# A change to a kernel

A Trainium2 kernel in Tile. Each change is traced through the code before it is run; then its result is given, and at the end why.

## The inputs

From the reference program:

~~~python
D_MODEL = 1024
BATCH = 1
SEQ = 128
DEPTH = 2
DEC_BATCH = 1
DEC_SEQ = 512
PAST_LEN = 128
GRID_W = 64
N_EVEN = (DEPTH + 1) // 2
N_ODD = DEPTH // 2
NA_HEADS = 8
NA_HEAD_DIM = 64
NA_WIDTH = NA_HEADS * NA_HEAD_DIM
NA_ROWS_MAX = 8
NA_COLS = 16
RPB_ROWS = 2 * NA_ROWS_MAX - 1
RPB_COLS = 2 * NA_COLS - 1
LRU_WIDTH = 512
LRU_BLOCKS = 8
LRU_BLOCK = LRU_WIDTH // LRU_BLOCKS
LRU_C = 8.0
CONV_WIDTH = 4
CONV_PAD_L = 2
CONV_PAD_R = 1
DIFF_HEADS = 8
DIFF_HEAD_DIM = 64
DIFF_WIDTH = DIFF_HEADS * 2 * DIFF_HEAD_DIM
EVEN_IN = 4 * NA_WIDTH + 2 * LRU_WIDTH
EVEN_OUT = NA_WIDTH + LRU_WIDTH
ODD_IN = 4 * DIFF_WIDTH
ROPE_BASE = 10000.0
Q_BLOCK = 128
EPS = 1e-6
NEG_INF = -1e30
kernel_name = 'hybrid_natten_rglru_diffattn_prefix_step'
~~~

The reference program's inputs, by name, type and shape:

~~~text
x_prompt: float32 [1, 128, 1024]
x_sample: float32 [1, 512, 1024]
c: float32 [1, 1024]
cache_na_k: float32 [1, 1, 128, 8, 64]
cache_na_v: float32 [1, 1, 128, 8, 64]
state_lru: float32 [1, 1, 2, 512]
cache_diff_k: float32 [1, 1, 128, 8, 128]
cache_diff_v: float32 [1, 1, 128, 8, 128]
c_ctx: float32 [1024]
e_norm: float32 [1, 1024]
e_ada_w: float32 [1, 1024, 3072]
e_ada_b: float32 [1, 3072]
e_w_in: float32 [1, 1024, 3072]
e_rpb: float32 [1, 8, 15, 31]
e_conv_w: float32 [1, 4, 512]
e_conv_b: float32 [1, 512]
e_lru_wa: float32 [1, 2, 8, 64, 64]
e_lru_ba: float32 [1, 2, 512]
e_lru_wx: float32 [1, 2, 8, 64, 64]
e_lru_bx: float32 [1, 2, 512]
e_lru_lam: float32 [1, 2, 512]
e_w_out: float32 [1, 1024, 1024]
o_norm: float32 [1, 1024]
o_ada_w: float32 [1, 1024, 3072]
o_ada_b: float32 [1, 3072]
o_w_in: float32 [1, 1024, 4096]
o_lq1: float32 [1, 64]
o_lk1: float32 [1, 64]
o_lq2: float32 [1, 64]
o_lk2: float32 [1, 64]
o_sub_g: float32 [1, 128]
o_w_out: float32 [1, 1024, 1024]
final_norm: float32 [1024]
~~~

## The kernel

This version passes the check below. Parts that the changes do not touch are left out, as marked.

~~~python
import heapq
import math
from contextlib import ExitStack
import numpy as np
import concourse.bass as bass
import concourse.tile as tile
from concourse import mybir
F32 = mybir.dt.float32
F32R = mybir.dt.float32r
BF16 = mybir.dt.bfloat16
AF = mybir.ActivationFunctionType
ALU = mybir.AluOpType
AX = mybir.AxisListType
PSUM = bass.MemoryType.PSUM
DRAM = bass.MemoryType.DRAM
D = 1024
KT = 8
LAT = 512
CTX = 128
TOK = LAT + CTX
HALF = TOK // 2
NB = LAT - HALF
XL = LAT + CTX + 4
CO = LAT + 4
EPS = 1e-6
NEG = -1e30
LAM_INIT = 0.8 - 0.6 * math.exp(-0.3)
KINDS = (0, 1, 1, 2)
# ... lines 29 to 35 stand in the diff
    V, S, G, PE, SP = nc.vector, nc.scalar, nc.gpsimd, nc.tensor, nc.sync
    A, B = slice(0, 64), slice(64, 128)
    ROWS = (A, B)
    def sbuf(stack, name, **kw):
        return stack.enter_context(tc.tile_pool(name=name, bufs=1, reuse_waits="tile", **kw))
    class Psum:
        def __init__(self, stack, name, **bufs):
            self.pools = {
                tag: stack.enter_context(tc.tile_pool(name=f"{name}_{tag}", bufs=n, space=PSUM, reuse_waits="tile"))
                for tag, n in bufs.items()
            }
        def __call__(self, tag, name, shape=(128, 512)):
            return self.pools[tag].tile(list(shape), F32, tag=tag, name=name)
    const = ctx.enter_context(tc.tile_pool(name="const", bufs=1))
    main = ctx.enter_context(tc.tile_pool(name="main", bufs=1))
    wp = ctx.enter_context(tc.tile_pool(name="wp", bufs=3))
    dram = ctx.enter_context(tc.tile_pool(name="dram", bufs=1, space=DRAM))
    spill = dram.tile([5, 128, D], F32, tag="spill", name="spill")
    spill2 = dram.tile([5, 128, D], F32, tag="spill2", name="spill2")
    def cload(name, shape, eng=G):
        t = const.tile(list(shape), F32, tag=name, name=name)
        eng.dma_start(t, I[name])
        return t
    def split(hi, lo, src, lag=0.0, eng=V):
        S.copy(hi, src)
        after(lag, lambda: eng.tensor_tensor(lo, src, hi.bitcast(F32), ALU.subtract))
    class Weights:
# ... lines 63 to 66 left out
        def add(self, src, shape, name, pool=None, bufs=None):
            self.todo.append((src, shape, name, pool or wp, bufs))
            return len(self.todo) - 1
        def load(self, n):
            while self.loaded <= min(n, len(self.todo) - 1, self.done + 1):
                src, shape, name, _, _ = self.todo[self.loaded]
                st = wp.tile(list(shape), F32, tag="wst", name=name + "_st", bufs=2)
# ... lines 74 to 76 left out
        def split(self, n, lag=0.0):
            while self.done <= min(n, len(self.todo) - 1) and self.done != self.hold:
                self.load(self.done)
                src, shape, name, pool, bufs = self.todo[self.done]
                pool = self.pools.get(pool, pool) if isinstance(pool, str) else pool
                if callable(pool):
                    hi, lo = pool()
                else:
                    hi = pool.tile(list(shape), F32R, tag="whi", name=name + "_hi", bufs=bufs)
                    lo = pool.tile(list(shape), F32R, tag="wlo", name=name + "_lo", bufs=bufs)
                st = self.staged.pop(self.done)
                eng = G if name.rstrip("0123456789") in POOL.get(self.phase, ()) else V
                for c in range(2) if self.done == 0 else (slice(None),):
                    split(hi[:, c], lo[:, c], st[:, c], lag, eng)
                self.ready[self.done] = (hi, lo)
                self.done += 1
                self.load(self.done + 1)
        def get(self, n):
            self.split(n)
            return self.ready[n]
        def ahead(self, n):
            z = self.phase
            self.split(n + 1, LAGS[z][0])
            after(LAGS[z][1], lambda: self.split(n + 2, LAGS[z][0]))
    W = Weights()
    clock = {"now": None, "side": [], "n": 0}
    def at(pos, fn):
        clock["n"] += 1
        heapq.heappush(clock["side"], (pos, clock["n"], fn))
    def after(lag, fn):
        if clock["now"] is None or not lag:
            fn()
        else:
            at(clock["now"] + lag, fn)
    def run(fill, side=()):
        clock["now"] = 0.0
        for pos, fn in side:
            at(pos, fn)
        q = clock["side"]
        for cost, fn in fill:
# ... lines 117 to 120 left out
        while q:
            clock["now"], _, fn = heapq.heappop(q)
# ... lines 123 to 146 left out
    S.activation(th, cvec, AF.Tanh, scale=0.5)
    sc = const.tile([128, KT, 32], F32, tag="csilu", name="csilu")
    V.scalar_tensor_tensor(sc, th, 1.0, cvec, ALU.add, ALU.mult)
# ... lines 150 to 155 left out
    def lru_consts():
        ops = [
            lambda: V.tensor_scalar_mul(lb, lb, 0.5),
            lambda: S.activation(u0, lam, AF.Abs),
            lambda: S.activation(u0, u0, AF.Exp, scale=-1.0),
# ... lines 161 to 169 left out
        return ops + [
            lambda: V.scalar_tensor_tensor(u2, u2, 2.0, u0, ALU.mult, ALU.mult),
            lambda: V.tensor_tensor(u3, u3, u2, ALU.add),
# ... lines 173 to 175 left out
    hT_hi = main.tile([128, KT, TOK], F32R, tag="hT_hi", name="hT_hi")
    hT_lo = main.tile([128, KT, TOK], F32R, tag="hT_lo", name="hT_lo")
    oT = main.tile([128, KT, TOK], F32, tag="oT", name="oT")
    def rms(xt, pool, name):
        junk = pool.tile([128, D], BF16, tag="junk", name="junk" + name)
        ssq = pool.tile([128, 1], F32, tag="ssq", name="ssq" + name, bufs=4)
        S.activation(junk, xt, AF.Square, accum_out=ssq)
        v = pool.tile([128, 1], F32, tag="var", name="var" + name, bufs=4)
        V.tensor_scalar(v, ssq, 1.0 / D, EPS, ALU.mult, ALU.add)
        r = pool.tile([128, 1], F32, tag="rstd", name="rstd" + name, bufs=4)
        G.tensor_tensor(r, v, mhalf, ALU.pow)
# ... lines 187 to 190 left out
    wv_id = [W.add(I["e_wv"][q], [128, 2, 512], f"wv{q}") for q in range(4)]
    xn = []
    def ada_load(L, j, pool, bufs):
        sts = []
        for q in range(2):
            st = pool.tile([128, 4, 256], F32, tag="ast", name=f"ast{L}{j}{q}", bufs=bufs)
            SP.dma_start(st, I[f"{L}_ada_w"][j, q])
            sts.append(st)
        return sts
    def ada_mod(L, j, sts):
# ... lines 201 to 206 left out
        S.copy(msb, pa[:, 0:256])
        return msb
    def ada_fin(L, j, msb, pre=None):
# ... lines 210 to 217 left out
        V.tensor_scalar(M[:, j, 0:2], p2[:, 0:2], adab[L][:, 2 * j : 2 * j + 1], None, ALU.add)
        V.tensor_scalar(M[:, j, 2:4], p2[:, 2:4], adab[L][:, 2 * j + 1 : 2 * j + 2], normg[L][:, j : j + 1], ALU.add, ALU.mult)
        return p2
    ast = {0: ada_load("e", 0, zp, 6)}
    for t in range(5):
        xt = zp.tile([128, D], F32, tag=f"x{t}", name=f"x{t}")
        SP.dma_start(xt, xsrc[t])
        xn.append(xt)
# ... lines 226 to 238 left out
    def warm(n):
        for _ in range(n):
            PE.matmul(vps[3][:, 0:128], ident, ident, start=True, stop=True)
    def e0_h(j):
# ... lines 243 to 246 left out
        hf = zp.tile([128, TOK], F32, tag="hf", name=f"hf{j}", bufs=2)
# ... lines 248 to 251 left out
        S.activation(hf[:, 0:LAT], tp, AF.Identity, bias=M[:, j, 0:1], scale=M[:, j, 2:3])
        if j == 0:
            V.tensor_scalar_mul(xn[4], xn[4], r)
            split(hT_hi[:, j, 0:LAT], hT_lo[:, j, 0:LAT], hf[:, 0:LAT])
            W.split(0)
            tr4(tq)
        V.tensor_scalar(hf[:, LAT:TOK], tq[:, 128:256], M[:, j, 3:4], M[:, j, 1:2], ALU.mult, ALU.add)
        if j == 0:
            warm(3)
        c = slice(0 if j else LAT, TOK)
        split(hT_hi[:, j, c], hT_lo[:, j, c], hf[:, c])
        for eng, eT, hT in ((G, hE_hi, hT_hi), (V, hE_lo, hT_lo)):
            eng.tensor_copy(eT[:, j].rearrange("p (a b) -> p a b", b=64),
                            hT[:, j, 0:LAT].rearrange("p (a b) -> p a b", b=64)[:, 0:8:7, :])
    def e0_v(j, tiles):
        wh, wl = W.get(wv_id[j // 2])
        wh, wl = wh[:, j % 2], wl[:, j % 2]
        for t in tiles:
            if t == 3:
                ah, al = hE_hi[:, j], hE_lo[:, j]
            else:
                sl = slice(64 + 128 * t, 192 + 128 * t) if t < 3 else slice(LAT, TOK)
# ... lines 274 to 279 left out
    convw = cload("conv", [128, 4, 5])
    lb = cload("lru_b", [128, 16])
    st0 = cload("lru_s", [128, 8])
    for j in range(KT):
        if j % 2 == 0:
            W.load(j // 2 + 1)
        if j + 4 < KT:
            ast[j + 4] = ada_load("e", j + 4, zp, 6)
        if j and j + 1 < KT:
            e0_h(j + 1)
        if j and j + 2 < KT:
            msb[j + 2] = ada_mod("e", j + 2, ast.pop(j + 2))
        if j % 2 == 1 and j + 1 < KT:
            W.split(j // 2 + 1)
        if j:
            e0_v(j, (0, 1, 2, 4, 3))
        else:
            e0_v(0, (0, 1, 2))
            msb[1] = ada_mod("e", 1, ast.pop(1))
            e0_v(0, (4, 3))
            e0_h(1)
            msb[2] = ada_mod("e", 2, ast.pop(2))
    def wcol(wname, idx, name):
        return W.add(I[wname][idx], [128, KT, 128], name)
    wid = {"q0": wcol("e_w", 0, "q0"), "k0": wcol("e_w", 4, "k0")}
    for i in range(4):
        wid[f"ga{i}"] = wcol("e_w", 8 + i, f"ga{i}")
        if i < 3:
# ... lines 308 to 314 stand in the diff
        if kind == "oa":
            woa.append([W.add(I["e_wo"][i, q], [128, 2, 512], f"woea{i}{q}") for q in range(2)])
        else:
            wid[f"{kind}{i}"] = wcol("e_w", (12 if kind == "xb" else 16) + i, f"{kind}{i}")
    wob = [[W.add(I["e_wo"][half, 2 + q], [128, 2, 512], f"woeb{half}{q}", *(("op", 2) if half else ())) for q in range(2)] for half in range(2)]
    W.hold = wob[1][0]
    W.ahead(3)
    for t in range(4):
        src = vps[t].rearrange("p (h d) -> p h d", d=64)
        S.copy(Vhl[t][:, :, 0:64], src)
        V.tensor_tensor(Vhl[t][:, :, 64:128], src, Vhl[t][:, :, 0:64].bitcast(F32), ALU.subtract)
    S.copy(Vc, vps[4])
    SP.dma_start(O["na_v"], Vc)
    e0.close()
    e1 = ExitStack()
    ep = sbuf(e1, "e1")
    ps = Psum(e1, "e1", pj=3, s=2, t=2, o=1)
    def proj(n, name, evac):
        cur = {}
        def task(hb, kt):
            if kt == 0:
                cur["ps"] = ps("pj", f"{name}_{hb}")
            wh, wl = W.get(n)
            c = slice(HALF * hb, HALF * hb + HALF)
            mm3(cur["ps"][:, 0:HALF], wh[:, kt], wl[:, kt], hT_hi[:, kt, c], hT_lo[:, kt, c], kt == 0, kt == KT - 1)
            if hb == 0 and kt == 1:
                W.ahead(n)
            if kt == KT - 1:
                evac(hb, cur["ps"])
        return [(0.41, lambda hb=hb, kt=kt: task(hb, kt)) for hb in range(2) for kt in range(KT)]
    def proj_raw(pool, n, name, scale, tag, done):
        st = {}
        def evac(hb, pp):
            if hb == 0:
                st["raw"] = pool.tile([128, LAT], F32, tag=tag, name="raw" + name, bufs=1)
                S.activation(st["raw"][:, 0:HALF], pp[:, 0:HALF], AF.Copy, scale=scale)
            else:
                st["cx"] = pool.tile([128, CTX], F32, tag=tag + "c", name="rawc" + name, bufs=2)
                S.activation(st["raw"][:, HALF:LAT], pp[:, 0:NB], AF.Copy, scale=scale)
                S.activation(st["cx"], pp[:, NB:HALF], AF.Copy, scale=scale)
                done(st["raw"], st["cx"])
        return proj(n, name, evac)
    def proj_silu(pool, n, name, done, out=None, tag="sgt"):
        st = {"sg": out}
        def evac(hb, pp):
            if hb == 0 and out is None:
                st["sg"] = pool.tile([128, TOK], F32, tag="sg", name="sg" + name, bufs=2)
            t = pool.tile([128, HALF], F32, tag=tag, name=f"sgt{name}{hb}")
            S.activation(t, pp[:, 0:HALF], AF.Tanh, scale=0.5)
            V.scalar_tensor_tensor(st["sg"][:, HALF * hb : HALF * hb + HALF], t, 1.0, pp[:, 0:HALF], ALU.add, ALU.mult)
            if hb == 1:
                done(st["sg"])
        return proj(n, name, evac)
    def stack_q(Q, r, lag=0.0):
        S.copy(Q[A, 0], r[A])
        S.copy(Q[B, 1], r[B])
        V.tensor_tensor(Q[B, 0], r[A], Q[A, 0].bitcast(F32), ALU.subtract)
        V.tensor_tensor(Q[A, 1], r[B], Q[B, 1].bitcast(F32), ALU.subtract)
    def stack_k(KH, KL, r):
        S.copy(KH[A, 0], r[A])
        S.copy(KH[B, 1], r[B])
# ... lines 376 to 379 left out
    def low_keys(pool, name, n):
        tiles = [pool.tile([128, 2, n], F32R, tag=f"{name}{b}", name=f"{name}{b}") for b in range(2)]
        for kl in tiles:
            G.memset(kl[B, 0, 0:LAT].bitcast(F32), 0.0)
            G.memset(kl[A, 1, 0:LAT].bitcast(F32), 0.0)
        return tiles
    def ctx_scores(pool, qc, kc, name, banks):
# ... lines 387 to 391 left out
        def rest():
            for a in range(2):
                V.tensor_reduce(nm[:, a : a + 1], banks[a], AX.X, ALU.max, negate=True)
                S.activation(p[:, a], banks[a], AF.Exp, bias=nm[:, a : a + 1], accum_out=rs[:, a : a + 1])
        return p, rs, rest
    def store_k(pool, kc, name, dst, tp):
        PE.transpose(tp, kc, ident)
        def rest():
            kr = pool.tile([128, 128], F32, tag="kr", name="kr" + name, bufs=1)
            S.copy(kr, tp)
            SP.dma_start(dst, kr)
        return rest
    def load_r(pool, tag, name, shape):
        st = pool.tile(list(shape), F32, tag=tag, name=name + "_st")
        SP.dma_start(st, I[name])
        t = const.tile(list(shape), F32R, tag=name, name=name)
        return t, lambda: G.tensor_copy(t, st)
    cst = ep.tile([128, 4, 256], F32, tag="ast", name="cst_k", bufs=2)
    SP.dma_start(cst, I["na_ckT"].rearrange("p (a b) -> p a b", b=256))
    cst2 = ep.tile([128, 8, 64], F32, tag="otmp", name="cst_v", bufs=2)
    SP.dma_start(cst2, I["na_cv"].rearrange("p (h d) -> p h d", d=64))
    CKH = ep.tile([128, 8, 128], F32R, tag="CKH", name="CKH")
    CKL = ep.tile([128, 8, 128], F32R, tag="CKL", name="CKL")
    def caches():
        split(CKH[:].rearrange("p a b -> p (a b)"), CKL[:].rearrange("p a b -> p (a b)"), cst[:].rearrange("p a b -> p (a b)"))
        S.copy(Vhl[4][:, :, 0:64], cst2)
# ... lines 418 to 422 left out
    KLs = low_keys(ep, "KL", LAT)
    Tms = []
    for n in range(2):
        Tm = ep.tile([128, 3, 384], F32, tag=f"Tm{n}", name=f"Tm{n}")
        G.memset(Tm[:, :, 256:384], 0.0)
        G.memset(Tm[:, 0, 64:128], NEG)
        G.memset(Tm[:, 2, 128:192], NEG)
        Tms.append(Tm)
    def biases(h):
        rb = ep.tile([128, 8, 48], F32, tag="rb", name=f"rb{h}", bufs=1)
        SP.dma_start(rb, I["rpb"][h])
        Tm = Tms[h % 2]
        for kind, d0, jj, n, mask in (
            (0, 0, 8, 8, "low"), (0, 16, 16, 8, ""), (0, 24, 24, 8, "high"), (1, 0, 0, 16, "low"), (1, 16, 16, 16, "high"),
            (2, 0, 0, 8, "low"), (2, 8, 8, 8, ""), (2, 24, 16, 8, "high"),
        ):
            src = rb[:, :, jj + 8 : jj + 8 + n].rearrange("p r j -> p j r")
            dst = Tm[:, kind, 8 * d0 : 8 * (d0 + n)].rearrange("p (j r) -> p j r", r=8)
            if mask == "low":
                G.affine_select(dst, src, pattern=[[8, n], [0, 8]], compare_op=ALU.is_ge, fill=NEG,
                                base=8 * jj + 7, channel_multiplier=-1)
            elif mask == "high":
                G.affine_select(dst, src, pattern=[[-8, n], [0, 8]], compare_op=ALU.is_ge, fill=NEG,
                                base=120 - 8 * jj, channel_multiplier=1)
            else:
                G.tensor_copy(dst, src)
    pair = {}
    def na_head(i, a, pos):
        h = 2 * i + a
        rows = ROWS[a]
        st = {"P": [], "rs": [], "T": {}}
        def score(t):
# ... lines 455 to 461 left out
            p = ep.tile([128, 384], F32, tag="P", name=f"P{h}{t}", bufs=6)
            nm = ep.tile([128, 1], F32, tag="nm", name=f"nm{h}{t}", bufs=4)
            rs = ep.tile([128, 1], F32, tag="rs", name=f"rs{h}{t}", bufs=4)
            V.tensor_tensor_reduce(p, sp[:, 0:384], Tms[h % 2][:, KINDS[t], :], -1.0, 3.0e38, ALU.add, ALU.min, nm)
            S.activation(p, p, AF.Exp, bias=nm, scale=-1.0, accum_out=rs)
            st["P"].append(p)
            st["rs"].append(rs)
            if t:
                norm(t - 1)
        def norm(t):
            V.reciprocal(st["rs"][t], st["rs"][t])
            V.tensor_scalar_mul(st["P"][t], st["P"][t], st["rs"][t])
        def trans(gi):
            P = st["P"]
            if gi == 0:
                blocks = [P[0][:, 128:256], P[1][:, 0:128], P[1][:, 128:256], P[2][:, 0:128]]
            elif gi == 1:
                blocks = [P[t][:, 256:384] for t in range(4)]
            else:
                blocks = [P[2][:, 128:256], P[3][:, 0:128], P[0][:, 0:128], P[3][:, 128:256]]
            tp = ps("t", f"pt{h}{gi}")
            for n, b in enumerate(blocks):
                PE.transpose(tp[:, 128 * n : 128 * n + 128], b, ident)
            ph = ep.tile([128, 512], F32R, tag="PTh", name=f"PTh{h}{gi}", bufs=2)
            pl = ep.tile([128, 512], F32R, tag="PTl", name=f"PTl{h}{gi}", bufs=2)
            split(ph[:], pl[:], tp[:], 0.0)
            st["T"][gi] = (ph, pl)
        def pv(gi):
# ... lines 490 to 497 left out
            for g in order:
# ... lines 499 to 506 left out
                for vt, dst, c in parts:
                    for x, pp in enumerate((ph, pl)):
                        mv = pp[:, c].rearrange("p (a b) -> p a b", b=128) if vt == 3 else pp[:, c]
                        PE.matmul(dst, Vhl[vt][:, h, :], mv, start=(vt == 4 and x == 0), stop=(vt == 3 and x == 1))
        def fin():
            ob, sg = st["o"], pair[i]["sg"]
            tmp = ep.tile([128, 512], F32, tag="otmp", name=f"otmp{h}", bufs=2)
            S.copy(tmp[rows], ob[64:128])
            V.tensor_tensor(tmp[rows], ob[0:64], tmp[rows], ALU.add)
            V.scalar_tensor_tensor(oT[rows, i, 0:LAT], tmp[rows], 0.5, sg[rows, 0:LAT], ALU.mult, ALU.mult)
# ... lines 517 to 521 left out
    def na_ctx(i, pos):
        st = {}
        def c1():
            st["p"], st["rs"], rest = ctx_scores(ep, pair[i]["qc"], pair[i]["kc"], f"e{i}", [ps("s", f"cs{i}{a}")[:, 0:128] for a in range(2)])
            rest()
        def c2():
            store_k(ep, pair[i]["kc"], f"e{i}", O["na_k"][:, 128 * i : 128 * i + 128], ps("t", f"ktpe{i}")[:, 0:128])()
# ... lines 529 to 531 left out
        def c3():
# ... lines 533 to 535 left out
            st["pT"] = ep.tile([128, 256], F32, tag="cpT", name=f"cpT{i}")
            S.copy(st["pT"], tp[:, 0:256])
        def c4():
# ... lines 539 to 543 left out
            V.scalar_tensor_tensor(oT[:, i, LAT:TOK], po[:, 0:128], 0.5, pair[i]["sg"][:, LAT:TOK], ALU.mult, ALU.mult)
        return [(pos, c1), (pos + 2.65, c2), (pos + 3.8, c3), (pos + 7.15, c4)]
    def q_done(i):
        def f(r, cx):
            pair.setdefault(i, {})["Q"] = Q2 = ep.tile([128, 2, LAT], F32R, tag="Q", name=f"Q{i}", bufs=2)
            after(0.6, lambda: stack_q(Q2, r))
            pair[i]["qc"] = cx
        return f
    def k_done(i):
        def f(r, cx):
            pair[i]["KH"] = KH = ep.tile([128, 2, LAT], F32R, tag="KH", name=f"KH{i}", bufs=2)
            pair[i]["KL"] = KL = KLs[i % 2]
            after(2.4, lambda: stack_k(KH, KL, r))
            pair[i]["kc"] = cx
        return f
    def q_fill(i):
        return proj_raw(ep, wid[f"q{i}"], f"q{i}", 0.125, "rq", q_done(i))
    def k_fill(i):
        return proj_raw(ep, wid[f"k{i}"], f"k{i}", 1.0, "rk", k_done(i))
    ada_st = {}
    def ada_fill(j):
        def a():
            ada_st["m"] = ada_mod("o", j, ada_st.pop(j))
            if j + 1 < KT:
# ... lines 568 to 581 stand in the diff
            ja, jb = 4, 10
            jb = max(ja, jb)
            f += g[16 * n : 16 * n + ja] + a0 + g[16 * n + ja : 16 * n + jb] + a1 + g[16 * n + jb : 16 * n + 16]
        start = now + 5.6
        side += [(start, lambda h=2 * i + 1: biases(h))]
        side += na_head(i, 0, start) + na_head(i, 1, start + 8.65)
        side += na_ctx(i, start + 5.2)
        if i < 3:
            side += [(start + 9.0, lambda h=2 * i + 2: biases(h))]
        now += sum(c for c, _ in f)
        fill += f
    run(fill, side)
    e1.close()
    ev.close()
    eg = ExitStack()
    gp = sbuf(eg, "eg")
    gate = gp.tile([128, 2, D], F32, tag="gate", name="gate_e")
# ... lines 599 to 611 stand in the diff
        SP.dma_start(st, I["lru_w"][i])
        hi = lp.tile([128, 4, 128], F32R, tag="lwh", name=f"lwh{i}", bufs=2)
# ... lines 614 to 636 stand in the diff
        if g == 0:
            st["thr"] = lp.tile([128, 2, XL], F32, tag="thr", name=f"thr{i}", bufs=2)
            st["thi"] = lp.tile([128, 2, XL], F32, tag="thi", name=f"thi{i}", bufs=2)
        gh, gl = lw[i]
        pp = ps("g", f"g{i}{g}", (128, 2, 512))
        for hb in range(2):
            c = slice(HX * hb, HX * hb + HX)
            mm3(pp[:, hb, 0:HX], gh[:, g], gl[:, g], st["xh"][:, c], st["xl"][:, c], True, True)
        dst = st["thi"] if q else st["thr"]
        S.activation(dst[:, d].rearrange("p (a n) -> p a n", a=2), pp[:, :, 0:HX], AF.Tanh, scale=0.5,
                     bias=lb[:, 4 * i + g : 4 * i + g + 1])
    def lru_a(i):
        st = lru_st[i]
        thr, thi, xc = st["thr"], st["thi"], st["xc"]
        st["aa"] = aa = lp.tile([128, 2, XL], F32, tag="aa", name=f"aa{i}", bufs=2)
        st["ss"] = ss = lp.tile([128, 2, XL], F32, tag="ss", name=f"ss{i}")
        for d in range(2):
            k = 4 * d + i
            S.activation(aa[:, d], thr[:, d], AF.Exp, bias=ch[:, k : k + 1], scale=ch[:, k : k + 1])
            S.activation(thr[:, d], thr[:, d], AF.Tanh, bias=cn[:, k : k + 1], scale=cn[:, k : k + 1])
            V.scalar_tensor_tensor(thi[:, d], thi[:, d], 1.0, xc, ALU.add, ALU.mult)
        for d in range(2):
            G.tensor_tensor(ss[:, d], aa[:, d], aa[:, d], ALU.mult)
        after(3.1, lambda: V.scalar_tensor_tensor(thr, ss, 1.0, thr, ALU.add, ALU.mult))
    def lru_b(i):
        for j in (i - 1, i):
            S.activation(lru_st[j]["thr"], lru_st[j]["thr"], AF.Sqrt, scale=0.25)
        for j in (i - 1, i):
            thr, thi = lru_st[j]["thr"], lru_st[j]["thi"]
            for d in range(2):
                (V if ((1, 0), (0, 0), (1, 0), (0, 0))[j][d] else G).tensor_tensor(thi[:, d], thi[:, d], thr[:, d], ALU.mult)
            after(2.75 + (j - i + 1) * 2.0, lambda j=j: lru_c(j))
    def lru_c(i):
        st = lru_st[i]
        aa, hs, u = st["aa"], st["thr"], st["thi"]
        L, C = slice(0, LAT), slice(CO, CO + CTX)
        V.tensor_tensor_scan(hs[:, 0, L], aa[:, 0, L], u[:, 0, L], st0[:, i : i + 1], ALU.mult, ALU.add)
        V.tensor_tensor_scan(hs[:, 0, C], aa[:, 0, C], u[:, 0, C], 0.0, ALU.mult, ALU.add)
        def rev(x, s):
            return x[:, 1, s][:, ::-1]
        V.tensor_tensor_scan(rev(hs, L), rev(aa, L), rev(u, L), st0[:, 4 + i : 5 + i], ALU.mult, ALU.add)
        V.tensor_tensor_scan(rev(hs, C), rev(aa, C), rev(u, C), 0.0, ALU.mult, ALU.add)
        G.tensor_copy(fin[:, i : i + 1], hs[:, 0, CO + CTX - 1 : CO + CTX])
        G.tensor_copy(fin[:, 4 + i : 5 + i], hs[:, 1, CO : CO + 1])
        G.tensor_tensor(hs[:, 0], hs[:, 0], hs[:, 1], ALU.add)
        at(max(clock["now"] + 1.6, gb_end[i]), lambda: lru_d(i))
    def lru_d(i):
        hs = lru_st[i]["thr"]
        o = oT[:, 4 + i, 0:LAT].rearrange("p (c r) -> p r c", r=8)
        V.scalar_tensor_tensor(o, hs[:, 0, 0:LAT].rearrange("p (r c) -> p r c", c=64), 0.5, o, ALU.mult, ALU.mult)
        o = oT[:, 4 + i, LAT:TOK]
        V.scalar_tensor_tensor(o, hs[:, 0, CO : CO + CTX], 0.5, o, ALU.mult, ALU.mult)
    def out_fill(wids, kts, items, prep, tmp, xout, name, hooks):
        st = {}
        last = len(kts) - 1
        def mm(k, n):
# ... lines 693 to 705 left out
            if n == last:
                tm = tmp(k)
                V.tensor_tensor(tm, st["ps"], gate[:, t // 4, 512 * half : 512 * half + 512], ALU.mult)
                G_.tensor_tensor(x, x, tm, ALU.add)
                xout(t, half, x)
        return [(0.65, lambda k=k, n=n: mm(k, n)) for k in range(len(items)) for n in range(last + 1)]
    def gate_fill(L, out, pool, tag, bufs, gbufs=1):
        st = {}
        def load(half):
# ... lines 715 to 718 left out
            for q in range(4):
                t = pool.tile([128, 2, 512], F32, tag=tag, name=f"astg{L}{half}{q}", bufs=bufs)
                SP.dma_start(t, I[f"{L}_ada_g"][half, q])
                st[half].append(t)
        def mm(half):
# ... lines 724 to 734 left out
            split(gh[:], gl[:], pa[:])
            st["g", half] = (gh, gl)
        def bc(half):
            gh, gl = st["g", half]
            sl = slice(512 * half, 512 * half + 512)
            for v in range(2):
# ... lines 741 to 743 left out
                V.tensor_tensor(out()[:, v, sl], pg, st["bb"][:, sl], ALU.add)
        return lambda: load(0), [[(1.84, lambda: mm(0))], [(0.86, lambda: bc(0))], [(1.84, lambda: mm(1))], [(0.86, lambda: bc(1))]]
    selb, selb_cp = load_r(lp, "lws", "selb", [128, 2, 128])
    selb_cp()
    le0, ge = gate_fill("e", lambda: gate, lp, "ast", 5)
    le0()
    xa = []
    def prep_a(t, half):
        if not xa:
            xa.append([x2[:, n] for x2 in (lp.tile([128, 2, 512], F32, tag=tag, name="xae" + tag) for tag in ("xa", "gbias")) for n in range(2)])
        c = slice(128 * t, 128 * t + 128)
        if half == 0:
            xa.append(lp.tile([128, 2, 4, 128], F32R, tag="ast", name=f"ooa{t}", bufs=5))
            split(xa[-1][:, 0], xa[-1][:, 1], oT[:, 0:4, c])
        oo = xa[1 + t]
        x = xa[0][(t + 5 * half) % 4]
        SP.dma_start(x, xsrc[t][:, 512 * half : 512 * half + 512])
        return (lambda kt: oo[:, 0, kt]), (lambda kt: oo[:, 1, kt]), x, (V if (1, 0, 1, 0, 0, 1, 1, 0, 0, 0)[2 * t + half] else G)
    def tmp_a(k):
        return lp.tile([128, 512], F32, tag=("gsh", "gsl")[k % 2], name=f"optmpae{k}")
    def xout_ea(t, half, x):
        after(0.9, lambda: SP.dma_start(spill2[t, :, 512 * half : 512 * half + 512], x))
    hooks = {}
    for h in range(2):
        hooks[5 * h, 2] = lambda h=h: W.split(woa[h][0] + 2, 0.6)
# ... lines 769 to 801 stand in the diff
    def cache_v(pr):
        W.add(I["df_cv"][:, 256 * pr : 256 * pr + 256], [128, 256], f"cv{pr}", lambda: (vt[pr]["h"][4], vt[pr]["l"][4]))
    def v_alloc(pool, pr):
        vt[pr] = {
            "h": [pool.tile([128, 256], F32R, tag=f"Vh{t}", name=f"Vh{pr}{t}") for t in range(5)],
            "l": [pool.tile([128, 256], F32R, tag=f"Vl{t}", name=f"Vl{pr}{t}") for t in range(5)],
            "c": pool.tile([128, 256], F32, tag="vc", name=f"vc{pr}"),
        }
    vt = {}
    vq = ExitStack()
    vp0 = sbuf(vq, "vq")
    v_alloc(vp0, 0)
    e3 = ExitStack()
    op = sbuf(e3, "e3")
    ps = Psum(e3, "e3", pj=4, x=2)
    M = MT["o"]
    W.pools["op"], W.hold = op, None
    wvo = {0: [W.add(I["o_wv"][0, q], [128, 4, 256], f"owv0{q}") for q in range(2)]}
    wid["q0"] = wcol("o_w", 0, "dq0")
    wid["k0"] = wcol("o_w", 8, "dk0")
    cache_v(0)
    e3st = {}
    def prep_b(t, half):
        c = slice(512 * half, 512 * half + 512)
        if half == 0:
# ... lines 827 to 830 left out
            split(oh[:], ol[:], oT[:, 4:8, 128 * t : 128 * t + 128])
            e3st[t] = (xt, oh, ol)
        xt, oh, ol = e3st[t]
        return (lambda kt: oh[:, kt - 4]), (lambda kt: ol[:, kt - 4]), xt[:, c], G
    def tmp_b(k):
        return op.tile([128, 512], F32, tag="optmp", name=f"optmpe{k}", bufs=2)
    def xout_eb(t, half, x):
        if half:
            after(2.55, lambda: e3_norm(t))
    def e3_norm(t):
# ... lines 841 to 843 left out
        def scale():
# ... lines 845 to 847 left out
        after(0.85, scale)
    def e3_h(t):
# ... lines 850 to 854 left out
        for kt in range(KT):
            src = tp[:, kt // 4, 128 * (kt % 4) : 128 * (kt % 4) + 128]
            if kt < 4 or kt == 7:
                S.activation(hf[:, kt], src, AF.Identity, bias=M[:, kt, v : v + 1], scale=M[:, kt, 2 + v : 3 + v])
            else:
                V.tensor_scalar(hf[:, kt], src, M[:, kt, 2 + v : 3 + v], M[:, kt, v : v + 1], ALU.mult, ALU.add)
        sl = slice(128 * t, 128 * t + 128)
        split(hT_hi[:, :, sl], hT_lo[:, :, sl], hf[:], 2.35)
    def v_mm(pr, t, q):
# ... lines 864 to 867 left out
        pp = vt["ps"][:, 0:256]
        sl = slice(128 * t, 128 * t + 128)
        wh, wl = W.get(wvo[pr][q // 2])
        for kt in (2 * q, 2 * q + 1):
            mm3(pp, hT_hi[:, kt, sl], hT_lo[:, kt, sl], wh[:, kt % 4], wl[:, kt % 4], kt == 0, kt == KT - 1)
        if q == 3:
            d = vt[pr]
            if t < 4:
                split(d["h"][t][:], d["l"][t][:], pp)
            else:
                S.copy(d["c"], pp)
# ... lines 879 to 882 left out
    def new_gate():
        if not gate_o:
            gate_o.append(gp.tile([128, 2, D], F32, tag="gate", name="gate_o"))
        return gate_o[0]
    le0, go = gate_fill("o", new_gate, op, "ast", 4, 2)
    hooks = {(0, 0): lambda: W.split(wob[1][0], 1.0), (0, 2): lambda: W.split(wob[1][1], 1.0),
             (3, 1): lambda: W.split(wvo[0][0], 1.0), (9, 3): lambda: W.split(wvo[0][1], 1.0)}
    items = [(0, 0), (1, 0), (0, 1), (1, 1)] + [(t, h) for t in (2, 3, 4) for h in range(2)]
    fill = out_fill(wob, (4, 5, 6, 7), items, prep_b, tmp_b, xout_eb, "eb", hooks)
    side = [((14.1, 18.55, 25.2, 30.8, 35.4)[t], lambda t=t: e3_h(t)) for t in range(5)]
    vf = v_fill(0)
    fill += vf
    for z, part in ((48, go[3]), (41, go[2]), (43, go[1]), (28, go[0]), (11, [(0.0, le0)])):
        fill[z:z] = part
    W.phase = "E3"
    run(fill, side)
# ... lines 899 to 903 left out
    ropes = dp.tile([128, 2, LAT], F32, tag="ropes", name="ropes")
    SP.dma_start(ropes, I["rope"])
    subg = dp.tile([128, 1], F32, tag="subg", name="subg")
    G.dma_start(subg, I["sub_g"])
    lq = dp.tile([128, 4, 64], F32, tag="cp", name="lq")
    G.dma_start(lq, I["lq"])
# ... lines 910 to 913 left out
    def diff_consts():
        V.tensor_scalar(onesr, ident, 0.0, 1.0, ALU.mult, ALU.add)
        V.tensor_scalar_mul(subg, subg, 0.5 * (1.0 - LAM_INIT))
        V.tensor_tensor(ld, lq[:, 0:4:2], lq[:, 1:4:2], ALU.mult)
        V.tensor_reduce(le, ld, AX.X, ALU.add)
# ... lines 919 to 921 left out
    dKLs = low_keys(dp, "dKL", TOK)
    swap = [(k + 16) % 32 for k in range(32)]
    L = slice(0, LAT)
    hd = {}
    def rope(raw, name):
        t2 = dp.tile([128, LAT], F32, tag="t2", name="t2" + name)
        t3 = dp.tile([128, LAT], F32, tag="t3", name="t3" + name)
        V.tensor_tensor(t2, raw, ropes[:, 1], ALU.mult)
        G.tensor_tensor(raw, raw, ropes[:, 0], ALU.mult)
        V.stream_shuffle(t3, t2, swap)
        G.tensor_tensor(raw, raw, t3, ALU.add)
        return raw
    def dq_done(h):
        def f(r, cx):
            t1 = rope(r, f"dq{h}")
            hd[h] = {"Q": dp.tile([128, 2, LAT], F32R, tag="Q", name=f"dQ{h}", bufs=2), "qc": cx}
# ... lines 938 to 940 left out
            after(4.35, lambda: stack_q(hd[h]["Q"], t1))
        return f
    def dk_done(h):
        def f(r, cx):
# ... lines 945 to 947 left out
            def g():
                x["KH"] = KH = dp.tile([128, 2, TOK], F32R, tag="KH", name=f"dKH{h}", bufs=2)
                x["KL"] = KL = dKLs[h % 2]
                C, ck = slice(LAT, TOK), x["ck"]
                S.copy(KH[:, :, C], ck)
                V.tensor_tensor(KL[:, :, C], ck, KH[:, :, C].bitcast(F32), ALU.subtract)
                stack_k(KH[:, :, L], KL[:, :, L], t1)
            after(5.05, g)
        return f
    def score(h, t, a):
# ... lines 958 to 965 left out
        for b in range(2):
            ks = slice(HALF * b, HALF * b + HALF)
            PE.matmul(sp[:, b, 0:HALF], qs, KH[:, a, ks], start=True, stop=False)
            PE.matmul(sp[:, b, 0:HALF], qs, KL[:, a, ks], start=False, stop=True)
        rest = pend.pop(0)(sp[:, :, HALF : HALF + 128]) if pend else None
        V.tensor_reduce(nm[:, a : a + 1], sp[:, :, 0:HALF], AX.XY, ALU.max, negate=True)
        e = dp.tile([128, 2, HALF], F32, tag=f"e{a}", name=f"de{h}{t}{a}", bufs=(2 if a else 4))
        S.activation(e, sp[:, :, 0:HALF], AF.Exp, bias=nm[:, a : a + 1], accum_out=rs[:, a : a + 1])
# ... lines 974 to 978 left out
    def spare(name, fn):
        if left[0] > len(pend):
            pend.append(fn)
        else:
            fn(ps("t", name)[:, 0:256].rearrange("p (a n) -> p a n", a=2))()
    def combine(h, t):
# ... lines 985 to 988 left out
        V.scalar_tensor_tensor(e0_, e0_, rs[:, 0:1], e1_, ALU.mult, ALU.add)
    KG = ((0, 1), (2, 3), (4,))
    def trans(h, pp, g):
        x, n = hd[h], 256 * len(KG[g])
        tp = ps("t", f"dpt{h}{pp}{g}")
        for m, kt in enumerate(KG[g]):
            for c in range(2):
                p = x["e", 2 * pp + c, 0][:].rearrange("p a n -> p (a n)")
                PE.transpose(tp[:, 256 * m + 128 * c : 256 * m + 128 * c + 128], p[:, 128 * kt : 128 * kt + 128], ident)
        ph = dp.tile([128, 512], F32R, tag="PTh", name=f"dPTh{h}{pp}{g}", bufs=2)
        pl = dp.tile([128, 512], F32R, tag="PTl", name=f"dPTl{h}{pp}{g}", bufs=2)
        split(ph[:, 0:n], pl[:, 0:n], tp[:, 0:n], 0.45)
        x["T", g] = (ph, pl)
    def pv(h, pp, g):
        x = hd[h]
        if g == 0:
            x["o"] = ps("o", f"do{h}{pp}")
        d, c = vt[h // 2], slice(128 * (h % 2), 128 * (h % 2) + 128)
        ph, pl = x["T", g]
        for m, kt in enumerate(KG[g]):
            sl = slice(256 * m, 256 * m + 256)
            mm3(x["o"][:, 0:256], d["h"][kt][:, c], d["l"][kt][:, c], ph[:, sl], pl[:, sl], kt == 0, kt == 4)
    def head_end(h, pp):
        x, sl = hd[h], slice(256 * pp, 256 * pp + 256)
        if pp == 0:
            x["sq"] = dp.tile([128, TOK], F32, tag="sq", name=f"sq{h}")
        S.activation(x["sq"][:, sl], x["o"][:, 0:256], AF.Square)
        V.tensor_tensor(oT[:, h, sl], x["o"][:, 0:256], x["sg"][:, sl], ALU.mult)
    def ctx_tasks(h, pos):
        x = hd.setdefault(("c", h), {})
        def c1():
# ... lines 1020 to 1022 left out
            after(3.8, c2)
        def c2():
# ... lines 1025 to 1028 left out
            V.scalar_tensor_tensor(p[:, 0], p[:, 0], rs[:, 0:1], p[:, 1], ALU.mult, ALU.add)
            after(2.0, lambda: spare(f"dcpt{h}", c3))
        def c3(tp):
            PE.transpose(tp[:, 0], x["p"][:, 0], ident)
            def rest():
                x["pT"] = dp.tile([128, 128], F32, tag="kr", name=f"dcpT{h}")
                S.copy(x["pT"], tp[:, 0])
                after(1.55, lambda: spare(f"dcpo{h}", c4))
            return rest
        def c4(po):
# ... lines 1039 to 1041 left out
            def rest():
                S.activation(hd[h]["sq"][:, LAT:TOK], po, AF.Square)
                V.tensor_tensor(oT[:, h, LAT:TOK], po, hd[h]["sg"][:, LAT:TOK], ALU.mult)
# ... lines 1045 to 1047 left out
    def split67(h, t):
# ... lines 1049 to 1051 left out
        split(hi[:, h - 6], lo[:, h - 6], oT[:, h, 128 * t : 128 * t + 128])
    def norm_a(h, ts, qp, x):
        for n, t in enumerate(ts):
            PE.matmul(qp[:, n : n + 1], hd[h]["sq"][:, 128 * t : 128 * t + 128], ones, start=True, stop=True)
        def rest():
            x["r"] = r = dp.tile([128, len(ts)], F32, tag="sr", name=f"sr{h}{ts[0]}")
            V.tensor_scalar(r, qp[:, 0 : len(ts)], 1.0 / 128.0, EPS, ALU.mult, ALU.add)
            G.tensor_tensor(r, r, mhalf[:].to_broadcast([128, len(ts)]), ALU.pow)
        return rest
    def norm_b(h, ts, x):
# ... lines 1062 to 1067 left out
        for E, rr, tag in ((V, rh, "rh"), (G, rl, "rl")):
# ... lines 1069 to 1071 left out
            x["d"].append(d[:].rearrange("p a b -> p (a b)"))
    def norm_c(bank, x, c):
        for n, d in enumerate(x["d"]):
            PE.matmul(bank, onesr, d[:, c], start=(n == 0), stop=(n == 1))
    def norm_tasks(h, pos):
        x = {}
        ts = range(5)
        def n1(qp):
            rest = norm_a(h, ts, qp[:, 0], x)
            def go():
                rest()
                after(2.5, n2)
            return go
        def n2():
            norm_b(h, ts, x)
            after(4.7, n3)
        def n3():
            bp = ps("s", f"bp{h}", (128, 2, 512))
            for hb in range(2):
                norm_c(bp[:, hb, 0:HALF], x, slice(HALF * hb, HALF * hb + HALF))
            o = oT[:, h].rearrange("p (a n) -> p a n", a=2)
            V.scalar_tensor_tensor(o, o, subg, bp[:, :, 0:HALF], ALU.mult, ALU.mult)
            if h == 6:
                after(6.0, lambda: [split67(h, t) for t in range(5)])
        return [(pos, lambda: spare(f"qp{h}", n1))]
    def norm_last(part):
# ... lines 1098 to 1101 left out
        def n2():
            norm_b(7, ts, x)
            after((2.15, 3.15)[part], n3)
        def n3():
            bank = bp[:, 1, 0 : 128 * len(ts)]
            norm_c(bank, x, slice(0, 128 * len(ts)))
            for c, o in ((slice(256 * part, 256 * part + 256), 0), (slice(LAT, TOK), 256))[: 2 - part]:
                V.scalar_tensor_tensor(oT[:, 7, c], oT[:, 7, c], subg, bank[:, o : o + c.stop - c.start], ALU.mult, ALU.mult)
            for t in ts:
                split67(7, t)
        after((1.0, 0.5)[part], n2)
    v_alloc(dp, 1)
    seq = [(c[0], int(c[1])) for c in "q0 k0 q1 k1 g0 v1 q2 k2 g1 q3 k3 g2 v2 q4 k4 g3 q5 k5 g4 v3 q6 k6 g5 q7 k7 g6 g7".split()]
    off = {"q": 0, "k": 8, "g": 16}
    for kind, n in seq:
        if kind == "v":
            wvo[n] = [W.add(I["o_wv"][n, q], [128, 4, 256], f"owv{n}{q}") for q in range(2)]
            cache_v(n)
        elif (kind, n) not in (("q", 0), ("k", 0)):
            wid[f"{kind}{n}"] = wcol("o_w", off[kind] + n, f"d{kind}{n}")
    tail = (hT_hi[:, 6:8, 0:512], hT_lo[:, 6:8, 0:512])
    woa = [[W.add(I["o_wo"][half, q], [128, 2, 512], f"wooa{half}{q}", (lambda: tail) if half and not q else None)
            for q in range(3)] for half in range(2)]
    def last_w():
        return (dp.tile([128, 2, 512], F32R, tag="Q", name="woob1_hi", bufs=2),
                dp.tile([128, 2, TOK], F32R, tag="KH", name="woob1_lo", bufs=2)[:, :, 0:512])
    wob = [[W.add(I["o_wo"][half, 3], [128, 2, 512], f"woob{half}", last_w if half else None)] for half in range(2)]
    xa = []
    def x_odd(t, half):
        return oT[:, t, 0:512] if half else xa[t]
    def prep_oa(t, half):
# ... lines 1133 to 1135 left out
        if half == 0:
            c = slice(128 * t, 128 * t + 128)
            split(hT_hi[:, 0:6, c], hT_lo[:, 0:6, c], oT[:, 0:6, c])
            if t == 4:
                xa.append(dp.tile([128, 512], F32, tag="xa4", name="xa4")[:])
        x = x_odd(t, half)
        SP.dma_start(x, spill[t, :, 512 * half : 512 * half + 512])
        return (lambda kt: hT_hi[:, kt, 128 * t : 128 * t + 128]), (lambda kt: hT_lo[:, kt, 128 * t : 128 * t + 128]), x, G
# ... lines 1144 to 1146 left out
    fill, mark = [], {}
    now = 0.0
    for kind, n in seq:
        if kind == "g":
            def done(sg, n=n):
                hd[n]["sg"] = sg
            f = proj_silu(dp, wid[f"g{n}"], f"dg{n}", done, tag="t2")
        elif kind == "q":
            f = proj_raw(dp, wid[f"q{n}"], f"dq{n}", 0.125, "rq", dq_done(n))
        elif kind == "k":
            f = proj_raw(dp, wid[f"k{n}"], f"dk{n}", 1.0, "rk", dk_done(n))
# ... lines 1158 to 1161 left out
        fill += f
        now += sum(c for c, _ in f)
        mark[kind, n] = now
    hooks = {(0, 2): lambda: W.split(woa[1][0]), (4, 2): lambda: W.split(woa[1][1]), (4, 4): lambda: W.split(woa[1][2]),
             divmod(43, 6): lambda: W.split(wob[0][0]), divmod(53, 6): lambda: W.split(wob[1][0])}
    fill += out_fill(woa, range(6), [(t, h) for h in range(2) for t in range(5)], prep_oa, tmp_oa, lambda t, half, x: None, "oa", hooks)
    total = sum(c for c, _ in fill)
    side = []
    DT = (0.0, 0.0, 0.0, 0.0, 0.0, 0.0, 0.0, 0.0, 0.0, 0.0, 0.0, -0.15, 0.0, -0.15, 0.15, 0.0)
    T = []
    for h in range(8):
        T.append(max(mark["k", h] + 6.5, T[-1] + STEP + DT[2 * h] if T else 0.0))
        T.append(T[-1] + STEP + DT[2 * h + 1])
    T.append(T[-1] + STEP)
    for k in range(16):
        h, pp, p, q = k // 2, k % 2, T[k], T[k + 1]
        side += [(p + 2.05 * n, lambda h=h, t=2 * pp + n // 2, a=n % 2: score(h, t, a)) for n in range(4)]
        side += [(p + 6.21, lambda h=h, t=2 * pp: combine(h, t)), (p + 11.05, lambda h=h, t=2 * pp + 1: combine(h, t))]
        side += [(p + x, lambda h=h, pp=pp, g=g: trans(h, pp, g)) for g, x in enumerate((14.6, 17.85, 20.85))]
        side += [(p + x, lambda h=h, pp=pp, g=g: pv(h, pp, g)) for g, x in enumerate((19.6, 21.5, 24.1))]
# ... lines 1182 to 1238 left out
def _layout(inp):
# ... lines 1240 to 1265 left out
    A["e_w"] = c(np.stack(coltiles(w, cols)))
# ... lines 1267 to 1280 left out
    T = np.zeros((8, 16, 8, 8, 48), np.float32)
# ... lines 1282 to 1326 left out
    I = {k: nc.dram_tensor(f"in_{k}", a.shape, mybir.dt.from_np(a.dtype), kind="ExternalInput").ap() for k, a in arrays.items()}
# ... lines 1328 to 1348 left out
~~~

## The check

Each version is built for the chip and then run in the instruction-level simulator with its race detector on. The run must end, and the outputs must be finite and agree with the reference within bounds. A version can fail by a data race, a semaphore race, a deadlock, NaN or inf, wrong values, a read of memory that it has not written, or a refusal by the build. The simulator fills memory that was never written with NaN and refuses most reads of bytes that still belong to an earlier tile. Tile gives a tile its slot at its first write; tiles of one tag take their slots in the order in which the code first writes them, while other ready work may be reordered; a deadlock over slots is found when the kernel is built.

## Change 1, to the kernel above

~~~diff
--- before.py
+++ after.py
@@ -29,7 +29,7 @@
 KEYS = ((0, 64), (64, 128), (192, 128), (320, 64))
 LAGS = {"E1": (1.3, 0.0), "E2": (0.3, 3.75), "E3": (3.85, 1.65), "O": (1.0, 0.9)}
 POOL = {"E3": ("dq",), "O": ("dq", "dk", "dg", "owv")}
-LRU_ORD = "xb0 xb1 xb2 gb2 xb3 gb3 oa0 oa1"
+LRU_ORD = "xb2 gb0 xb3 gb1 gb2 gb3 oa0 oa1"
 KORD = (0, 2, 4, 6, 1, 3, 5, 7)
 def body(ctx, tc, I, O):
     nc = tc.nc
@@ -308,7 +308,7 @@
             wid[f"q{i + 1}"] = wcol("e_w", i + 1, f"q{i + 1}")
             wid[f"k{i + 1}"] = wcol("e_w", 5 + i, f"k{i + 1}")
     for i in range(2):
-        wid[f"gb{i}"] = wcol("e_w", 16 + i, f"gb{i}")
+        wid[f"xb{i}"] = wcol("e_w", 12 + i, f"xb{i}")
     order_e2 = [(w[:2], int(w[2])) for w in LRU_ORD.split()]
     woa = []
     for kind, i in order_e2:
@@ -568,14 +568,41 @@
                 ada_st[j + 1] = ada_load("o", j + 1, ep, 2)
         return [(0.92, a)], [(0.25, lambda: ada_fin("o", j, ada_st["m"]))]
     def gb_fill(i):
-        return proj_silu(ep if i < 2 else lp, wid[f"gb{i}"], f"gb{i}", lambda sg: None, oT[:, 4 + i])
+        return proj_silu(lp, wid[f"gb{i}"], f"gb{i}", lambda sg: None, oT[:, 4 + i])
+    lru_st = {}
+    xc01 = oT[:, 4:8].rearrange("p a n -> p (a n)")[:, 4 * TOK - 2 * XL :].rearrange("p (a n) -> p a n", a=2)
+    def xb_fill(i, XB):
+        def evac(hb, pp):
+            n, c0 = (HALF, 0) if hb == 0 else (NB, HALF // 8)
+            dst = XB[:, 2 : 2 + LAT].rearrange("p (r c) -> p c r", c=64)[:, c0 : c0 + n // 8, :]
+            S.copy(dst, pp[:, 0:n].rearrange("p (c r) -> p c r", r=8))
+            if hb:
+                S.copy(XB[:, CO + 2 : CO + 2 + CTX], pp[:, NB:HALF])
+                xc = xc01[:, i] if i < 2 else lp.tile([128, XL], F32, tag="xc", name=f"xc{i}", bufs=2)[:]
+                S.activation(xc, XB[:, 0:XL], AF.Identity, bias=convw[:, i, 4:5], scale=convw[:, i, 0:1])
+                for k in range(1, 4):
+                    V.scalar_tensor_tensor(xc, XB[:, k : k + XL], convw[:, i, k : k + 1], xc, ALU.mult, ALU.add)
+                lru_st[i] = {"xc": xc}
+                if i > 1:
+                    after(1.35, lambda: xb_split(i))
+        return proj(wid[f"xb{i}"], f"xb{i}", evac)
+    def xb_split(i):
+        st = lru_st[i]
+        st["xh"] = lp.tile([128, XL], F32R, tag="xh", name=f"xh{i}", bufs=2)
+        st["xl"] = lp.tile([128, XL], F32R, tag="xl", name=f"xl{i}", bufs=2)
+        split(st["xh"][:], st["xl"][:], st["xc"])
+    def conv_in(pool, n):
+        XB = pool.tile([128, XL + 4], F32, tag=f"XB{n}", name=f"XB{n}")
+        G.memset(XB, 0.0)
+        return XB
+    XBe = [conv_in(ep, n) for n in range(2)]
     fill = q_fill(0) + k_fill(0)
     side = [(6.0, caches), (7.0, lambda: ada_st.update({0: ada_load("o", 0, ep, 2)})), (8.0, lambda: biases(0))]
     side += [(1.0 + 0.8 * n, op) for n, op in enumerate(lru_consts())]
     now = sum(c for c, _ in fill)
     for i in range(4):
         f = proj_silu(ep, wid[f"ga{i}"], f"ga{i}", lambda sg, i=i: pair[i].update(sg=sg))
-        f += q_fill(i + 1) + k_fill(i + 1) if i < 3 else gb_fill(0) + gb_fill(1)
+        f += q_fill(i + 1) + k_fill(i + 1) if i < 3 else xb_fill(0, XBe[0]) + xb_fill(1, XBe[1])
         g, f = f[16:], f[:16]
         for n in range(2):
             a0, a1 = ada_fill(2 * i + n)
@@ -599,13 +626,8 @@
     e2 = ExitStack()
     lp = sbuf(e2, "e2")
     ps = Psum(e2, "e2", pj=4, g=2)
-    XBs = []
-    for n in range(2):
-        XB = lp.tile([128, XL + 4], F32, tag=f"XB{n}", name=f"XB{n}")
-        G.memset(XB, 0.0)
-        XBs.append(XB)
+    XBs = [conv_in(lp, n) for n in (2, 3)]
     HX = XL // 2
-    lru_st = {}
     lw = {}
     def lru_w(i):
         st = lp.tile([128, 4, 128], F32, tag="lws", name=f"lws{i}")
@@ -614,23 +636,6 @@
         lo = lp.tile([128, 4, 128], F32R, tag="lwl", name=f"lwl{i}", bufs=2)
         lw[i] = (hi, lo)
         return lambda: split(hi[:], lo[:], st[:])
-    def xb_fill(i):
-        XB = XBs[i % 2]
-        def evac(hb, pp):
-            n, c0 = (HALF, 0) if hb == 0 else (NB, HALF // 8)
-            dst = XB[:, 2 : 2 + LAT].rearrange("p (r c) -> p c r", c=64)[:, c0 : c0 + n // 8, :]
-            S.copy(dst, pp[:, 0:n].rearrange("p (c r) -> p c r", r=8))
-            if hb:
-                S.copy(XB[:, CO + 2 : CO + 2 + CTX], pp[:, NB:HALF])
-                xc = lp.tile([128, XL], F32, tag="xc", name=f"xc{i}", bufs=3)
-                S.activation(xc, XB[:, 0:XL], AF.Identity, bias=convw[:, i, 4:5], scale=convw[:, i, 0:1])
-                for k in range(1, 4):
-                    V.scalar_tensor_tensor(xc, XB[:, k : k + XL], convw[:, i, k : k + 1], xc, ALU.mult, ALU.add)
-                xh = lp.tile([128, XL], F32R, tag="xh", name=f"xh{i}", bufs=2)
-                xl = lp.tile([128, XL], F32R, tag="xl", name=f"xl{i}", bufs=2)
-                after(1.35, lambda: split(xh[:], xl[:], xc[:], 0.0))
-                lru_st[i] = {"xc": xc, "xh": xh, "xl": xl}
-        return proj(wid[f"xb{i}"], f"xb{i}", evac)
     def lru_gate(i, g):
         st = lru_st[i]
         d, q = g // 2, g % 2
@@ -769,33 +774,28 @@
         hooks[5 * h + 4, 2] = lambda h=h: W.split(woa[h][1] + 2, 0.6)
     fa = out_fill(woa, (0, 1, 2, 3), [(t, h) for h in range(2) for t in range(5)], prep_a, tmp_a, xout_ea, "ea", hooks)
     W.phase = "E2"
-    fill = xb_fill(0)
-    fill[0][1]()
-    fill = fill[1:]
+    fill = []
     gb_end, xb_end = [0.0] * 4, [0.0] * 4
-    xb_end[0] = sum(c for c, _ in fill) + 0.1
     parts = ge[:]
-    for kind, i in order_e2[1:]:
+    for kind, i in order_e2:
         if kind == "oa":
             fill += fa[20 * i : 20 * i + 20]
             continue
-        f = xb_fill(i) if kind == "xb" else gb_fill(i)
+        f = xb_fill(i, XBs[i - 2]) if kind == "xb" else gb_fill(i)
         for n in (0, 1):
             if parts:
                 z = (7, 14)[n]
                 f = f[:z] + parts.pop(0) + f[z:]
         fill += f
         (gb_end if kind == "gb" else xb_end)[i] = sum(c for c, _ in fill) + 0.1
-    side = []
-    p = 0.0
-    for i in range(4):
-        p = max(p, xb_end[i] + 6.7)
+    side = [(0.5, lambda: xb_split(0)), (3.5, lambda: xb_split(1))]
+    P = (4.5, 9.5, 29.0, 34.0)
+    for i, p in enumerate(P):
         side += [(p - 7.2, lambda i=i: lw.update({("s", i): lru_w(i)})), (p - 4.2, lambda i=i: lw[("s", i)]())]
-        side += [(p + (1.05, 1.2)[i // 2] * g, lambda i=i, g=g: lru_gate(i, g)) for g in range(4)]
+        side += [(p + 1.1 * g, lambda i=i, g=g: lru_gate(i, g)) for g in range(4)]
         side += [(p + 4.4, lambda i=i: lru_a(i))]
         if i % 2:
-            side += [(p + (10.5 if i == 1 else 9.55), lambda i=i: lru_b(i))]
-        p += (9.5, 17.95, 5.5, 0)[i]
+            side += [(p + 9.55, lambda i=i: lru_b(i))]
     run(fill, side)
     SP.dma_start(O["lru"], fin)
     e2.close()
~~~

### Trace

1. Diff in order.
 - `LRU_ORD` becomes `xb2 gb0 xb3 gb1 gb2 gb3 oa0 oa1`.
 - Weights registered after the loop become xb0, xb1 (`e_w` 12, 13).
 - `gb_fill` always uses `lp`, writing `oT[:, 4 + i]`.
 - `lru_st`, `xb_fill`, `xb_split` and `conv_in` move before E1. The view `xc01` over `oT[:, 4:8]` holds xc0 and xc1. Tiles XB0 and XB1 are in `ep`.
 - The i=3 fill of E1 runs xb0, xb1 instead of gb0, gb1.
 - E2: XB2 and XB3 in `lp`, tag `xc` at two buffers, the old `xb_fill` removed.
 - The E2 schedule: no early first task, splits at 0.5 and 3.5, P = (4.5, 9.5, 29, 34).

2. Weight order. `W` works in registration order with three slots of whi/wlo. Registration gives ..., ga3, xb0, xb1, xb2, gb0, xb3, gb1, gb2, gb3, woa. The fills use ga3, xb0, xb1 in E1, then `LRU_ORD` in E2. The order matches. `ahead(xb1)` prepares xb2 and gb0, which E2 consumes first. The last column weight before woa is still gb3, so the `hooks[0, 2]` split finds the same ring position. The parser takes `12 if kind == "xb" else 16` plus i, so gb0 reads 16 and xb2 reads 14. Each weight exists before `wid[...]` is evaluated.

3. Geometry of `xc01`. XL = 512+128+4 = 644 and TOK = 640. The flat view has 2560 columns; the slice begins at 2560 − 1288 = 1272. xc0 is 1272..1915 and xc1 is 1916..2559. The gates sit at gb0 0..639, gb1 640..1279, gb2 1280..1919, gb3 1920..2559. So gb1's second half (960..1279) overwrites the first eight columns of xc0, and gb2 and gb3 overwrite the rest. Question: does a read of xc come after such a write?

4. E2 fill times. A projection costs 16·0.41 = 6.56. xb2 carries go parts 1.84+0.86, ending at 9.26; gb0 carries the other two, ending at 18.52; xb3 ends at 25.08, gb1 at 31.64, gb2 at 38.20, gb3 at 44.76. Reads of xc0: `xb_split(0)` at 0.5 and `lru_a(0)` at 4.5+4.4 = 8.9. Reads of xc1: 3.5 and 13.9. The first conflicting write is the gb1 evacuation just before 31.64. All reads are traced earlier on the same tile `oT`, so Tile's access history makes each such write wait for them. gb0 at 0..639 misses both. No stale value follows.

5. E1 side of xc01. NA heads write `oT[rows, i, 0:LAT]` and ctx writes `oT[:, i, LAT:TOK]` for i 0..3 only, below the view. The conv writes all 644 columns by `S.activation` before the V accumulations read them. XB is 648 wide: memset, then 2..513 and 518..645; the largest shifted read ends at 3+644 = 647. Nothing unwritten is read. The view splits a contiguous row, and partitions stay in dim 0, as the Trainium skill's SBUF page requires.

6. xh/xl, two slots. xh0 is written at 0.5, xh1 at 3.5, and xh2 at the xb2 evacuation 8.85+1.35 = 10.2. xh2 takes xh0's slot, whose reads are `lru_gate(0, g)` at 4.5, 5.6, 6.7, 7.8. xh3 at about 26.0 takes xh1's slot, last read at 9.5+3.3 = 12.8. Gate 2 reads at 29.0..32.3 and gate 3 at 34.0..37.3, after both splits. No tile waits for a later-coded reader.

7. Gate weights. lru_w at −2.7, 2.3, 21.8, 26.8; splits at 0.3, 5.3, 24.8, 29.8. The single `lws` slot alternates load and split, after selb's copy. `lwh` slots are reused at 24.8 and 29.8, after 7.8 and 12.8. A negative position is only a heap key; the popping lines 117–120 are left out, though the pair's order is kept in any heap.

8. thr/thi/aa, two slots. lru_b(1) at 19.05; lru_c(0) at about 22, lru_c(1) at about 24. lru_d(0) at about 24; lru_d(1) at max(about 26, 31.74) = 31.74. thr2 is first written at 29.0, after lru_d(0); thr3 at 34.0, after 31.74. So the tight pair holds by 2.26. aa2 at 33.4 and aa3 at 38.4 come after the scans. ss has one slot: written at 8.9, its delayed read at 12.0, next writes 13.9, 33.4 (read 36.5), 38.4. All ordered.

9. Gate data for lru_d. gb1 evacuates before 31.64 and lru_d(1) reads at 31.74. lru_b(3) is at 43.55, with lru_c(2) and lru_c(3) at about 47 and 49, past gb2 38.3 and gb3 44.86. prep_b in E3 reads after the drained run. Values hold.

10. PSUM: E1 xb tasks use `ps("pj")` at call time, that is E1's three banks; E2 keeps pj 4 plus g 2×2 = 8 banks. `S.copy` from PSUM into SBUF is legal, and GpSimd only does the SBUF memset.

11. Space. E2 loses one xc slot (2576 B). E1 gains 2·2592 = 5184 B. Known E1: main 61440, wp 32768, Vhl about 20480 and ep about 88320 make 203008, and with XB 208192. The const pool, msb and Vc shapes are left out and come on top. The total cannot be closed from the printed lines; it stays the live risk. Placing xc in `oT` adds no bytes to E1.

12. Closing and reopening. XBe is last read by the xb1 conv; `e1.close()` lets `lp` reuse its bytes, and Tile's release of each tile depends on all accessors. xc0 and xc1 live in `main`, so they survive the close for the splits at 0.5 and 3.5.

13. Weighing. No ordering, slot or value fault was met. The riskiest new access is gb1's write over xc0's first eight columns, closed by `lru_a(0)` at 8.9 being traced before it on the tracked tile `oT`. The remaining doubt is a build refusal for space in E1. The forecast is a pass.

Verdict before the run: it passes the check (chance of passing: 74 in 100).

### Result

The version passed the check.

## Why change 1 passed

A near version deadlocked:

~~~text
DeadlockException: Deadlock detected!
Tile woea00_st_3237 (needed by I-3238, InstDMACopy from kernel.py::74) is waiting for a slot of tag 'wst' of pool 'wp' (bufs=2); all of that tag's slots are held by gb2_st_2916, gb3_st_3084.
Tile thr2_3135 (needed by I-3144, InstActivation from kernel.py::651) is waiting for a slot of tag 'thr' of pool 'e2' (bufs=2); all of that tag's slots are held by thr0_2918, thr1_3030.
Tile g22_3170 (needed by I-3171, InstMatmult from kernel.py::126) is waiting for a slot of tag 'g' of pool 'e2_g' (bufs=2); all of that tag's slots are held by g20_3137, g21_3148.
[cut]
~~~

From that version to this one:

~~~diff
--- before.py
+++ after.py
@@ -790,5 +790,5 @@
         (gb_end if kind == "gb" else xb_end)[i] = sum(c for c, _ in fill) + 0.1
     side = [(0.5, lambda: xb_split(0)), (3.5, lambda: xb_split(1))]
-    P = (4.5, 10.5, max(xb_end[2] + 6.7, 16.5), xb_end[3] + 6.7)
+    P = (4.5, 9.5, 29.0, 34.0)
     for i, p in enumerate(P):
         side += [(p - 7.2, lambda i=i: lw.update({("s", i): lru_w(i)})), (p - 4.2, lambda i=i: lw[("s", i)]())]
~~~

The place most easily broken is the two-slot `thr` tag. `thr2` needs `thr0`'s slot, and its first write is in `lru_gate(2, 0)`.

- **This version:** `P = (4.5, 9.5, 29.0, 34.0)`. `lru_b(1)` comes at 19.05, `lru_c(0)` at about 22, `lru_d(0)` at about 24, and `thr2` at 29.0. `lru_d(1)` waits for `gb_end[1]` = 31.74, and `thr3` comes at 34.0. Each old tile's last use is coded before the new first write.
- **Near version:** `max(xb_end[2] + 6.7, 16.5)` is max(16.06, 16.5) = 16.5. Its `lru_b(1)` stood at 20.05 and `lru_d(0)` at about 24.6. `thr2` was thus written in code before `thr0`'s Sqrt, scans and last read.

The message names this wait: `thr2_3135`, wanted by an InstActivation, with both slots held by `thr0_2918` and `thr1_3030`. The `g22` wait follows: `g20` is read by the activation into `thr2`, and `g21` by the one into `thi2`, a two-slot tag whose `thi0` is likewise still to be read in `lru_b(1)` and `lru_c(0)`. The `wst` wait for `woea00_st` is likely further back-up; the message is cut and does not print the whole cycle.

The rule comes from the stated slot behaviour and the message: a tag's slot must be freed by work that does not stand behind the write that wants it.

On a chip. No chip run of this version is shown, and a pass in the simulator leaves that open.

The trace in hindsight. The forecast was right. Step 8 decided it: `thr2` at 29.0 after `lru_d(0)` at about 24, and `thr3` at 34.0 after 31.74, a margin of 2.26 on recount. Step 13 nevertheless ranked gb1's write over xc0 as the riskiest access; the near run points to `thr`.

One false phrase, in step 4: "xb2 carries go parts". The code has `parts = ge[:]`; the costs 1.84 and 0.86 and the end 9.26 are right.

Step 11's 208192 B recounts; its doubt about space rested on left-out lines, and the pass settles that the build finds room. Step 7 leaned on the left-out heap loop for negative positions.

To carry over. When a hand-set schedule moves the first write of the third tile of a two-slot tag, compute the traced position of the first tile's last read, delayed callbacks included, and check that it comes earlier, or at least that it does not stand behind that write.
